# A change to a kernel

A Trainium2 kernel in raw Bass. Each change is traced through the code before it is run; then its result is given, and at the end why.

## The inputs

From the reference program:

~~~python
D_MODEL = 1024
BATCH = 1
SEQ = 512
DEPTH = 1
N_META = 16
BLOCK_Q = 128
A_HEADS = 8
A_HEAD_DIM = 64
A_WIDTH = A_HEADS * A_HEAD_DIM
IDX_HEADS = 8
IDX_DIM = 64
TOPK_MAX = 256
B_HEADS = 8
B_NOPE = 64
B_ROPE = 32
B_V = 64
B_WIDTH = B_HEADS * B_V
Q_LORA = 256
KV_LORA = 128
ROPE_THETA = 10000.0
REL_BUCKETS = 32
REL_MAX_DIST = 128
D_MIX = A_WIDTH + B_WIDTH
IN_SPLITS = (
    A_WIDTH,
    A_WIDTH,
    A_WIDTH,
    A_WIDTH,
    IDX_HEADS * IDX_DIM,
    IDX_DIM,
    IDX_HEADS,
    Q_LORA,
    KV_LORA,
    B_ROPE,
    B_WIDTH,
)
D_IN = sum(IN_SPLITS)
IN_OFFSETS = tuple(int(v) for v in np.cumsum(IN_SPLITS)[:-1])
ALPHA = (2.0 * DEPTH) ** 0.25
BETA = (8.0 * DEPTH) ** -0.25
LN_EPS = 1e-5
RMS_EPS = 1e-6
NEG = float(np.finfo(np.float32).min)
kernel_name = "hymba_dsa_mla_deepnorm"
_drawn_inputs = setup_inputs
def setup_inputs(seed: int = 0) -> dict:
    key = jax.random.key(seed)
    ks = jax.random.split(key, 16)
    f32 = jnp.float32
    nrm = lambda k, shape: jax.random.normal(k, shape, dtype=f32)
    return {
        "x": nrm(ks[0], (BATCH, SEQ, D_MODEL)),
        "meta_tokens": nrm(ks[1], (N_META, D_MODEL)),
        "ln_emb_g": 1.0 + 0.02 * nrm(ks[2], (D_MODEL,)),
        "ln_emb_b": 0.02 * nrm(ks[3], (D_MODEL,)),
        "w_in": nrm(ks[4], (DEPTH, D_MODEL, D_IN)) * D_MODEL ** -0.5,
        "w_uq": nrm(ks[5], (DEPTH, Q_LORA, B_HEADS * (B_NOPE + B_ROPE))) * Q_LORA ** -0.5,
        "q_norm_g": 1.0 + 0.02 * nrm(ks[6], (DEPTH, Q_LORA)),
        "w_ukv": nrm(ks[7], (DEPTH, KV_LORA, B_HEADS * (B_NOPE + B_V))) * KV_LORA ** -0.5,
        "kv_norm_g": 1.0 + 0.02 * nrm(ks[8], (DEPTH, KV_LORA)),
        "rel_bias": 0.2 * nrm(ks[9], (REL_BUCKETS, A_HEADS)),
        "w_out": nrm(ks[10], (DEPTH, D_MIX, D_MODEL)) * (D_MIX ** -0.5) * BETA,
        "ln_post_g": 1.0 + 0.02 * nrm(ks[11], (DEPTH, D_MODEL)),
        "ln_post_b": 0.02 * nrm(ks[12], (DEPTH, D_MODEL)),
    }
def setup_inputs(seed=0):
    import zlib
    import numpy as np
    out = dict(_drawn_inputs(seed))
    spreads = {}
    factors = {'ln_emb_g': 2.732,
     'ln_emb_b': 2.824,
     'q_norm_g': 8.0,
     'kv_norm_g': 8.0,
     'rel_bias': 8.0,
     'ln_post_g': 2.829,
     'ln_post_b': 2.887}
    for name, (base, spread) in spreads.items():
        noise = np.random.default_rng([zlib.crc32(name.encode()), seed]).standard_normal(out[name].shape)
        drawn = base * np.exp(spread * noise) if base else spread * noise
        out[name] = __import__('jax').numpy.asarray(drawn.astype(out[name].dtype))
    for name, factor in factors.items():
        out[name] = (out[name] * factor).astype(out[name].dtype)
    return out
~~~

## The kernel

This version passes the check below. Parts that the changes do not touch are left out, as marked.

~~~python
import math
from contextlib import ExitStack
import concourse.bass as bass
import concourse.mybir as mybir
import numpy as np
F32 = mybir.dt.float32
F32R = mybir.dt.float32r
BF16 = mybir.dt.bfloat16
ALU = mybir.AluOpType
ACT = mybir.ActivationFunctionType
AX_X = mybir.AxisListType.X
P = 128
D = 1024
DC = D // P
META = 16
NQ = 512
T = META + NQ
QT = NQ // P
TILES = [(4, META), (0, P), (1, P), (2, P), (3, P)]
HEADS = 8
HD = 64
PAIRS = HEADS // 2
ROPE = 32
QL = 256
KVL = 128
TOPK = 128
PICKED = TOPK - META
ROUNDS = PICKED // 8
SWAP = [*range(16, 32), *range(16)]
BUCKETS = 32
ALPHA = 2.0 ** 0.25
LN_EPS = 1e-5
RMS_EPS = 1e-6
SCALE_A = HD ** -0.5
SCALE_B = (HD + ROPE) ** -0.5
SCALE_W = HEADS ** -0.5
MASKED = float(2.0 ** 100)
FUTURE = -1e38
TAKEN = -3.4e38
QA, KA, VA, GA, QI, KI, WI, CQ, CKV, KPE, GB = 0, 512, 1024, 1536, 2048, 2560, 2624, 2632, 2888, 3016, 3048
CHUNKS = [(128 * j, min(128, T - 128 * j)) for j in range(5)]
NK = [META + 128 * (i + 1) for i in range(QT)]
POFF = [0, 144, 416, 816]
PW = 1344
SOFF = [800, 0, 1024, 272]
UNITS = [[3, 1, 0], [2]]
CO = [0, 512, 912, 1184, 1328]
IOFF = [896, 1024, 512, 0]
IW = 1280
VECW = 656
RING = 4
RAW = 3
BLOCKS = [("cq", 0), ("cq", 1), ("ckv", 0), ("kk", 0), ("qi", 0), ("qi", 1), ("gate", 0), ("gate", 1), ("qi", 2),
# ... lines 54 to 58 left out
EXTRA = [("out", 4), ("out", 5)]
NB = {b: n for n, b in enumerate(BLOCKS)}
UPQ = [(("uv", 0), 4), (("uqk", 2), 0), (("uqk", 2), 2), (("uqk", 2), 4)]
UPK = [(("uv", 0), 6), (("uv", 0), 7), (("uqk", 2), 6), (("uqk", 2), 7)]
SLOT, PREV = [], []
# ... lines 64 to 73 left out
LOW_BY_DVE = [b in (("out", 0), ("out", 2), ("out", 4)) for b in BLOCKS]
HIGH_BY_DVE = [b in (("cq", 0), ("cq", 1)) for b in BLOCKS]
def last_reader(b):
    kind, n = BLOCKS[b]
    return {"ckv": ("ckv", 0, 1), "kk": ("kk", 0, 1),
            "uqpe": ("qpe", 1, 0), "uv": ("kn", 1, 1), "uqk": ("kn", 3, 1), "va": ("va", n // 2, 4),
            "ka": ("ka", n, 1), "out": ("out", n, 3)}.get(kind, (kind, n, 0))
def schedule():
    order, loaded = [], [0]
    def need(block, extra=0):
        while loaded[0] < len(BLOCKS) and (loaded[0] <= NB[block] or extra):
            prev = PREV[loaded[0]]
            if (prev is not None and ("J",) + last_reader(prev) not in order
                    or BLOCKS[loaded[0]] in EXTRA and ("S", 2 * HEADS - 1) not in order):
                assert loaded[0] > NB[block], (block, BLOCKS[prev])
                break
            extra -= loaded[0] > NB[block]
            order.append(("W", loaded[0]))
            loaded[0] += 1
    def job(kind, n=0, m=0, extra=1):
        block = {"cq": ("cq", 1), "ckv": ("ckv", 0), "kk": ("kk", 0), "qpe": ("uqpe", 0), "uv": ("uv", 0),
                 "qn": UPQ[n % PAIRS][0], "kn": UPK[n % PAIRS][0], "va": ("va", 2 * n + 1)}.get(kind, (kind, n))
        need(block)
        order.append(("J", kind, n, m))
        need(block, extra)
# ... lines 99 to 118 left out
    def pick(count):
        for _ in range(min(count, len(halves))):
            order.append(("TOPK", *halves.pop(0)))
# ... lines 122 to 132 left out
            order.append(("KPE",))
        if h in (3, 4):
            order.append(("CAST", h - 3))
    job("qpe", 1)
    pick(2)
    job("gate", 6)
    need(BLOCKS[0], 2)
    pick(5)
    job("uv", 0, 0, extra=0)
    job("uv", 0, 1, extra=0)
    job("gate", 7, extra=0)
    job("uv", 0, 2, extra=0)
    job("uv", 0, 3, extra=0)
    order.append(("ZERO",))
    job("qn", 0, extra=0)
    job("kn", 0, 0, extra=0)
    job("kn", 0, 1, extra=0)
    job("uv", 0, 4, extra=0)
    order.append(("QPE", 0))
    pick(3)
    job("va", 0, 0)
    va = [(g, t) for g in range(2) for t in range(5)][1:]
    outs = [(g, t) for g in range(4) for t in range(QT)]
# ... lines 156 to 224 left out
ORDER = schedule()
JOBS = [s[1:] for s in ORDER if s[0] == "J"]
NJ = {j: n for n, j in enumerate(JOBS)}
EMPTY = {"cq": (1, 0), "ckv": (1, 0), "kk": (4, 2), "qi": (1, 1), "gate": (1, 0), "qpe": (0, 2), "uv": (1, 0),
         "qn": (1, 1), "kn": (1, 1), "va": (1, 0), "qa": (2, 2), "ka": (4, 4), "out": (0, 1), "tq": (2, 0)}
BY_ACT, BY_DVE = [0], [0]
for _j in JOBS:
    BY_ACT.append(BY_ACT[-1] + EMPTY[_j[0]][0])
    BY_DVE.append(BY_DVE[-1] + EMPTY[_j[0]][1])
BLOCK_OF = {"cq": lambda n, m: [("cq", 0), ("cq", 1)], "ckv": lambda n, m: [("ckv", 0)],
# ... lines 235 to 237 left out
MIXED = [s[1] for s in ORDER if s[0] == "MIX"]
LAST_JOB = [NJ[last_reader(_b)] for _b in range(len(BLOCKS))]
LAST_IN_JOB = max(n for n, j in enumerate(JOBS) if j[0] not in ("out", "tq"))
TOPK_HALF = [(3,), (0, 1, 2)]
def build(nc, x, meta, ln_emb_g, ln_emb_b, rel_bias, ln_post_g, ln_post_b, weights, gains, onehot, cos_t,
          sin_t, out):
    vec_dram = nc.dram_tensor("bias_vector", (HEADS, VECW), F32, kind="Internal").ap()
    bias_dram = nc.dram_tensor("bias_by_distance", (HEADS, P, VECW), F32, kind="Internal").ap()
    ctx = ExitStack()
    with ctx:
        def sb(name, shape, dt=F32, into=None):
            return (into or ctx).enter_context(nc.sbuf_tensor(name, shape, dt))
        def sem(name):
            return ctx.enter_context(nc.semaphore(name))
# ... lines 252 to 257 left out
        pr = sb("pr", [P, 2, PW])
# ... lines 259 to 262 left out
            iw = sb("iw", [P, IW], into=first)
            tmp = sb("tmp", [P, 2, NQ], into=first)
        mbh = sb("mbh", [P, 4, NQ], F32R)
        mbl = sb("mbl", [P, 4, NQ], F32R)
        pad_m = sb("pad_m", [P, 768])
# ... lines 268 to 270 left out
        identb = sb("identb", [P, P], BF16)
        causal = sb("causal", [P, 144], BF16)
        wi = sb("wi", [P, QT, HEADS])
        top8 = sb("top8", [P, QT, 8])
        st = sb("st", [P, 5, 2, 6])
        st4 = sb("st4", [P, 4, 6])
        mv = sb("mv", [P, 5, 2])
# ... lines 278 to 287 left out
        eps_ln = sb("eps_ln", [P, 1])
        eps_rms = sb("eps_rms", [P, 1])
        with ExitStack() as latent:
            k_b = sb("k_b", [96, 2, T], into=latent)
            q_b = sb("q_b", [96, 2, NQ], into=latent)
            cqh = sb("cqh", [P, 2, NQ], F32R, latent)
            cql = sb("cql", [P, 2, NQ], F32R, latent)
            ckh = sb("ckh", [P, T], F32R, latent)
            ckl = sb("ckl", [P, T], F32R, latent)
            qpe = sb("qpe", [P, 2, NQ], into=latent)
            cos_sb = sb("cos_sb", [P, T], into=latent)
            sin_sb = sb("sin_sb", [P, T], into=latent)
        with ExitStack() as output:
            wxh = sb("wxh", [P, DC, 2 * P], F32R, output)
            wxl = sb("wxl", [P, DC, 2 * P], F32R, output)
        sparse = ctx.enter_context(ExitStack())
        bias = sb("bias", [P, HEADS, T], into=sparse)
        ks = sb("ks", [P, 2, 2, T], F32R, sparse)
        pad = sb("pad", [P, 1152], into=sparse)
        with ExitStack() as index:
            ki = sb("ki", [P, 2, T], F32R, index)
            ci = sb("ci", [P, NQ], into=index)
# ... lines 310 to 316 left out
        post_g, post_b = pr[:, 0, 0:D], pr[:, 1, 0:D]
        oh_sb = iw[0:BUCKETS, 0:VECW]
        vec_sb = mix[0:HEADS, 0:2, :].rearrange("p a n -> p (a n)")[:, 0:VECW]
        ps_s = ctx.enter_context(nc.psum_tensor("ps_s", [P, 1536], F32))
        ps_t = ctx.enter_context(nc.psum_tensor("ps_t", [P, 1024], F32))
        ps_o = ctx.enter_context(nc.psum_tensor("ps_o", [P, 512], F32))
        ps_j = ctx.enter_context(nc.psum_tensor("ps_j", [P, 2, 512], F32))
# ... lines 324 to 332 left out
        qpe_in = sem("qpe_in")
# ... lines 334 to 359 left out
        job_act = sem("job_act")
        job_dve = sem("job_dve")
        rope_t = sem("rope_t")
        ss_mm = sem("ss_mm")
# ... lines 364 to 371 left out
        i_add = sem("i_add")
        topk = [sem("topk_long"), sem("topk_short")]
        masked = sem("masked")
# ... lines 375 to 387 left out
        bn_s = sem("bn_s")
        eps = sem("eps")
        kp = sem("kp")
        squared = sem("squared")
        rope_m = sem("rope_m")
        def hbank(c):
            return (ps_s[:, 512:1024], ps_o[:, :], ps_t[:, 512:1024], ps_s[:, 1024:1536])[c % 4]
        def ibank(h, u):
            w = (512, 512, 256)[u]
            if h % 2 == 0:
                return ps_s[:, 512 * u:512 * u + w]
            return ps_o[:, 0:w] if u == 2 else ps_t[:, 512 * u:512 * u + w]
        def vec_bank(n):
            return (ps_s[0:HEADS, 0:512], ps_t[0:HEADS, P:P + VECW - 512])[n]
        def mixed(low_, c):
            if c < 4:
                return (hl if low_ else hh)[:, c, 0:NQ]
            return (mbl if low_ else mbh)[:, c - 4, :]
        def cells(buf, b):
            kind = BLOCKS[b][0]
            rows = 4 if kind == "uqpe" else DC
            cols = {"kk": HD + ROPE + HEADS}.get(kind, P)
            return buf[:, 0:rows, 0:cols]
        def raw_of(b):
            return cells(raw[:, b % RAW, :, :], b)
        def ring_of(high, b):
            buf, slot = (wh if high else wl), SLOT[b]
            if slot >= RING:
                buf, slot = (wxh if high else wxl), slot - RING
            return cells(buf[:, :, slot * P:slot * P + P], b)
        def low_made(eng, b):
            eng.wait_ge(w_low, max(LOW_BY_DVE[:b + 1].count(False), 2))
            if any(LOW_BY_DVE[:b + 1]):
                eng.wait_ge(w_low_dve, LOW_BY_DVE[:b + 1].count(True))
        def slot_free(eng, b):
            if PREV[b] is not None:
                eng.wait_ge(job_mm, LAST_JOB[PREV[b]] + 1)
            if SLOT[b] >= RING:
                eng.wait_ge(s_min, 8 * HEADS)
        def high_made(eng, b):
            if HIGH_BY_DVE[b]:
                eng.wait_ge(w_high_dve, HIGH_BY_DVE[:b + 1].count(True))
            else:
                eng.wait_ge(w_high, HIGH_BY_DVE[:b + 1].count(False))
        def low_part(eng, b, done):
            high_made(eng, b)
            slot_free(eng, b)
            eng.tensor_tensor(ring_of(False, b), raw_of(b), ring_of(True, b).bitcast(F32),
                              ALU.subtract).then_inc(done, 1)
        def high_part(act, b):
            act.wait_ge(raw_in[b % RAW], 16 * (b // RAW + 1))
            slot_free(act, b)
            act.activation(ring_of(True, b), raw_of(b), ACT.Copy).then_inc(w_high, 1)
        def q_free(act, kind, n):
            if kind == "qi" and n >= 2:
                act.wait_ge(i_mm, 3 * (n - 1))
            if kind == "qa":
                act.wait_ge(i_mm, 3 * PAIRS)
                if n >= 2:
                    act.wait_ge(s_mm, 2 * (HEADS + 2 * n - 2))
        def k_free(act, n):
            if n:
                act.wait_ge(s_mm, 2 * (HEADS + 2 * n))
            else:
                act.wait_ge(s_mm, 2 * HEADS)
                act.wait_ge(job_mm, NJ["kn", PAIRS - 1, 1] + 1)
                act.wait_ge(rope_t, 2)
                act.wait_ge(low_dve, 3)
                act.wait_ge(kp, 5)
                act.wait_ge(qpe_in, 32 * PAIRS)
        block = ctx.enter_context(nc.Block())
        @block.sync
# ... lines 460 to 488 left out
        def _(pool):
# ... lines 490 to 503 left out
            for stage, *arg in ORDER:
# ... lines 505 to 514 left out
                elif stage == "RES":
# ... lines 516 to 520 left out
                    else:
                        pool.wait_ge(res_done, 2 * t + 1)
                        pool.tensor_tensor(res[:, t, :], res[:, t, :], emb_b, ALU.add).then_inc(res_done, 1)
                elif stage == "KPE":
                    k0, k1 = k_b[HD:HD + ROPE, 0, :], k_b[HD:HD + ROPE, 1, :]
                    low_made(pool, max(x[1] for x in ORDER[:ORDER.index(("KPE",))] if x[0] == "W"))
                    pool.wait_ge(res_done, 2 * QT)
                    pool.wait_ge(kp, 1)
                    pool.wait_ge(tab_in, 32)
                    pool.tensor_tensor(k1, k1, cos_sb[HD:HD + ROPE, :], ALU.mult).then_inc(kp, 1)
                    pool.tensor_tensor(k0, k0, sin_sb[HD:HD + ROPE, :], ALU.mult).then_inc(kp, 1)
                    pool.wait_ge(kp, 3)
                    pool.tensor_tensor(k0, k0, k1, ALU.add).then_inc(kp, 1)
                    pool.wait_ge(kp, 4)
                    pool.tensor_copy(k1, k0).then_inc(kp, 1)
                    pool.wait_ge(kp, 5)
                elif stage == "ZERO":
                    pool.wait_ge(res_done, 2 * QT)
                    for k in range(2):
# ... lines 540 to 558 left out
        def _(act):
            def spread_bias(h):
                src = bass.AP(bias_dram.tensor, h * P * VECW, [[VECW - 1, P], [1, T]])
                act.dma_start(bias[:, h, :], src).then_inc(bias_in[h], 16)
# ... lines 563 to 585 left out
            for stage, *arg in ORDER:
# ... lines 587 to 589 left out
                elif stage == "J":
# ... lines 591 to 599 left out
                    elif kind == "kk":
                        for v in range(2):
                            act.activation(ki[HD * v:HD * v + HD, 0, 264 * m:264 * m + 264], bank[0:HD, 0:264],
                                           ACT.Copy).then_inc(job_act, 1)
                        act.activation(k_b[HD:HD + ROPE, 1, 264 * m:264 * m + 264], bank[HD:HD + ROPE, 0:264],
                                       ACT.Copy).then_inc(job_act, 1)
                        a, b = (META, 0) if m == 0 else (0, 264 - META)
                        act.activation(wit[:, b:b + 264 - a], bank[HD + ROPE:HD + ROPE + HEADS, a:264],
                                       ACT.Copy).then_inc(job_act, 1)
                    elif kind == "qi":
                        q_free(act, kind, n)
# ... lines 611 to 620 left out
                    elif kind == "uv":
                        r = CHUNKS[m][1]
                        act.activation(v_b[0:r, m, :], bank[0:r, :], ACT.Copy).then_inc(job_act, 1)
                    elif kind == "qn":
                        if n:
                            act.wait_ge(s_mm, 4 * n)
                        act.activation(q_b[0:HD, 0, :], bank[0:HD, :], ACT.Copy, scale=-SCALE_B).then_inc(job_act, 1)
                    elif kind == "kn":
                        if n:
                            act.wait_ge(s_mm, 4 * n)
                        act.activation(k_b[0:HD, 0, 264 * m:264 * m + 264], bank[0:HD, 0:264],
                                       ACT.Copy).then_inc(job_act, 1)
                    elif kind == "va":
                        r = CHUNKS[m][1]
                        if n == 0 and m == 0:
# ... lines 636 to 645 left out
                    elif kind == "ka":
                        k_free(act, n)
                        for e in range(2):
                            for v in range(2):
                                act.activation(ks[HD * v:HD * v + HD, e, v, 264 * m:264 * m + 264],
                                               bank[HD * e:HD * e + HD, 0:264], ACT.Copy).then_inc(job_act, 1)
                elif stage == "QPE":
                    n = arg[0]
                    act.wait_ge(rope_t, n // 2 + 1)
                    if n:
                        act.wait_ge(s_mm, 4 * n)
                    for e in range(2):
                        r = 32 * ((2 * n + e) % 4)
                        act.dma_start(q_b[HD:HD + 32, e, :], qpe[r:r + 32, n // 2, :]).then_inc(qpe_in, 16)
                elif stage == "BIAS":
                    act.wait_ge(rep_out, 16)
                    act.wait_ge(s_mm, 2 * HEADS)
                    act.wait_ge(job_mm, NJ["kn", PAIRS - 1, 1] + 1)
                    act.wait_ge(rope_t, 2)
                    act.wait_ge(low_dve, 3)
                    act.wait_ge(kp, 5)
                    act.wait_ge(qpe_in, 32 * PAIRS)
                    spread_bias(0)
                elif stage == "VEC":
# ... lines 670 to 702 left out
                elif stage == "X":
                    g = arg[0]
                    k = g % 2
                    for n, i in enumerate(UNITS[0] + UNITS[1]):
# ... lines 707 to 710 left out
                            act.wait_ge(r_done, 2 * (g - 1))
                        if n == 0 and g < 2:
                            act.wait_ge(i_add, 4 * HEADS)
                        dst = pr[:, k, POFF[i]:POFF[i] + NK[i]]
                        src = ps_s[:, SOFF[i]:SOFF[i] + NK[i]] if g < HEADS else dst
                        act.activation(dst, src, ACT.Exp, bias=mn[:, k, n:n + 1], scale=-1.0,
                                       accum_out=den[:, k, n:n + 1]).then_inc(e_done, 1)
# ... lines 718 to 743 left out
        def _(dve):
# ... lines 745 to 789 left out
            for stage, *arg in ORDER:
# ... lines 791 to 793 left out
                elif stage == "J":
# ... lines 795 to 818 left out
                    elif kind == "qa":
                        for e in range(2):
                            dve.wait_ge(job_act, BY_ACT[j] + e + 1)
                            dve.scalar_tensor_tensor(out=qs[HD:P, n % 2, e, :], in0=bank[HD * e:HD * e + HD, :],
                                                     scalar=-SCALE_A,
                                                     in1=qs[0:HD, n % 2, e, :].bitcast(F32),
                                                     op0=ALU.mult, op1=ALU.subtract).then_inc(job_dve, 1)
                    elif kind == "qpe":
                        dve.wait_ge(tab_in, 32)
                        dve.wait_ge(normed, 3)
                        if n:
                            dve.wait_ge(rope_t, n)
                        dve.stream_shuffle(tmp[:, 1, :], bank, SWAP).then_inc(job_dve, 1)
                        dve.scalar_tensor_tensor(out=tmp[:, 0, :], in0=bank, scalar=-SCALE_B, in1=cos_sb[:, META:T],
                                                 op0=ALU.mult, op1=ALU.mult).then_inc(job_dve, 1)
                        dve.wait_ge(job_dve, BY_DVE[j + 1])
                        dve.scalar_tensor_tensor(out=tmp[:, 1, :], in0=tmp[:, 1, :], scalar=-SCALE_B,
                                                 in1=sin_sb[:, META:T], op0=ALU.mult, op1=ALU.mult).then_inc(rope_m, 1)
                        dve.wait_ge(rope_m, n + 1)
                        dve.tensor_tensor(qpe[:, n, :], tmp[:, 0, :], tmp[:, 1, :], ALU.add).then_inc(rope_t, 1)
                    elif kind == "qn":
                        if n:
                            dve.wait_ge(s_mm, 4 * n)
                        dve.tensor_scalar(q_b[0:HD, 1, :], bank[HD:P, :], -SCALE_B, None, ALU.mult).then_inc(job_dve, 1)
                    elif kind == "kn":
                        if n:
                            dve.wait_ge(s_mm, 4 * n)
                        dve.tensor_copy(k_b[0:HD, 1, 264 * m:264 * m + 264], bank[HD:P, 0:264]).then_inc(job_dve, 1)
                    elif kind == "ka":
                        s = slice(264 * m, 264 * m + 264)
                        for e in range(2):
# ... lines 850 to 855 left out
                    elif kind == "out":
# ... lines 857 to 862 left out
                        else:
                            dve.wait_ge(job_dve, BY_DVE[NJ["out", n - 4, m] + 1])
                            dve.tensor_tensor(y, y, bank[:, 0:256], ALU.add).then_inc(job_dve, 1)
                elif stage == "SWAP":
                    dve.wait_ge(job_act, BY_ACT[NJ["kk", 0, 1] + 1])
                    dve.stream_shuffle(k_b[HD:HD + ROPE, 0, :], k_b[HD:HD + ROPE, 1, :], SWAP).then_inc(kp, 1)
                elif stage == "NORM":
                    n = arg[0]
                    dve.wait_ge(root, (6, 8)[n])
# ... lines 872 to 882 left out
                elif stage == "I":
# ... lines 884 to 888 left out
                    for n, (i, u) in enumerate([(3, 0), (2, 1), (0, 1), (1, 2)]):
# ... lines 890 to 894 left out
                        dve.scalar_tensor_tensor(out=iw[:, s], in0=ibank(h, u)[:, a:a + P * (i + 1)], scalar=wi[:, i, h:h + 1],
                                                 in1=iw[:, s] if h else ci[:, NQ - P * (i + 1):NQ],
                                                 op0=ALU.mult, op1=ALU.add).then_inc(i_add, 1)
                elif stage == "TOPK":
                    r, half = arg
                    tiles, done = TOPK_HALF[half], topk[half]
                    if r == 0:
                        dve.wait_ge(i_add, 4 * HEADS)
                    for n, i in enumerate(tiles):
                        if r:
                            dve.wait_ge(done, len(tiles) * (2 * r - 1) + n + 1)
                        dve.max(top8[:, i, :], iw[:, IOFF[i]:IOFF[i] + P * (i + 1)]).then_inc(done, 1)
                    for n, i in enumerate(tiles):
                        a = iw[:, IOFF[i]:IOFF[i] + P * (i + 1)]
                        dve.wait_ge(done, len(tiles) * 2 * r + n + 1)
                        dve.match_replace(out=a, in_to_replace=top8[:, i, :], in_values=a,
                                          imm_value=TAKEN).then_inc(done, 1)
                elif stage == "MASK":
                    for half in range(2):
                        dve.wait_ge(topk[half], 2 * len(TOPK_HALF[half]) * ROUNDS)
                    for i in range(QT):
                        dve.tensor_scalar(mask[:, POFF[i] + META:POFF[i] + NK[i]],
                                          iw[:, IOFF[i]:IOFF[i] + P * (i + 1)], TAKEN, MASKED, ALU.is_gt,
                                          ALU.mult).then_inc(masked, 1)
                    dve.wait_ge(masked, QT)
                    dve.tensor_tensor(mask[:, 0:144], mask[:, 0:144], causal[:, :], ALU.add).then_inc(masked, 1)
                elif stage == "S":
                    g = arg[0]
# ... lines 923 to 1019 left out
        def _(pe):
# ... lines 1021 to 1033 left out
            def spread(c):
                for t in range(QT):
                    last = pe.transpose(hbank(c)[:, t * P:(t + 1) * P], res[:, t, c * P:(c + 1) * P], ident[:, :])
                last.then_inc(x_t, 1)
# ... lines 1038 to 1041 left out
            def passes(dst, weights, states, rows, flip=False, ready=None, part=(True, True)):
                (wa, wb), (ha, hb) = weights, states
                n, count = 0, 3 * len(rows)
                for r in rows:
                    if ready:
                        ready(r)
                    for w, h in ((wa, ha), (wa, hb), (wb, ha)):
                        a, b = (h(r), w(r)) if flip else (w(r), h(r))
                        last = pe.matmul(dst, a, b, start=n == 0 and part[0], stop=n == count - 1 and part[1])
                        n += 1
                return last
            def both(high, low_, f):
                return (lambda r: f(high, r)), (lambda r: f(low_, r))
            def output_part(n, m, start, end):
                high, low_, s = wh, wl, SLOT[NB["out", n]] * P
                if s >= RING * P:
                    high, low_, s = wxh, wxl, s - RING * P
                base = 4 if n < 4 else 0
                def ready(i):
                    pe.wait_ge(mix_h, MIXED.index(base + i) + 1)
                    pe.wait_ge(mix_l, MIXED.index(base + i) + 1)
                dst = ps_j[:, NJ["out", n, m] % 2, 0:256].rearrange("p (a n) -> p a n", a=2)
                return passes(dst, both(high, low_, lambda x, i: x[:, 2 * i:2 * i + 2, s:s + P]),
                              both(False, True, lambda x, i: mixed(x, base + i)[:, m * P:m * P + P]), range(start, end),
                              flip=True, ready=ready if n in (0, 4, 5) and m == 0 else None, part=(start == 0, end == 4))
            for stage, *arg in ORDER:
# ... lines 1068 to 1202 left out
                elif stage == "S":
# ... lines 1204 to 1206 left out
                    if g < HEADS and e == 0:
                        n = NJ["kn", p, 1] + 1
                        pe.wait_ge(job_act, BY_ACT[n])
                        pe.wait_ge(job_dve, BY_DVE[n])
                        pe.wait_ge(qpe_in, 32 * (p + 1))
                        if p == 0:
                            pe.wait_ge(kp, 5)
                    if g >= HEADS and e == 0:
                        n = max(NJ["ka", p, 1], NJ["qa", p, 0]) + 1
                        pe.wait_ge(job_act, BY_ACT[n])
                        pe.wait_ge(job_dve, BY_DVE[n])
                        if p == 0:
                            pe.wait_ge(masked, QT + 1)
                    for u, tiles in enumerate(UNITS):
# ... lines 1221 to 1226 left out
                        for i in tiles:
                            for a, b in ([(0, 240), (240, 528)] if i == 3 else [(0, NK[i])]):
                                dst = ps_s[:, SOFF[i] + a:SOFF[i] + b]
                                if g < HEADS:
                                    c0 = NK[i] - 144
                                    pe.matmul(dst, q_b[:, e, i * P:(i + 1) * P], k_b[:, e, a:b], start=True,
                                              stop=b <= c0)
                                    if b > c0:
                                        lo = max(a, c0)
                                        last = pe.matmul(ps_s[:, SOFF[i] + lo:SOFF[i] + b], identb[:, :],
# ... lines 1237 to 1291 left out
    for b, (kind, n) in enumerate(BLOCKS):
# ... lines 1293 to 1296 left out
        elif kind in ("uqpe", "uv", "uqk"):
# ... lines 1298 to 1315 left out
def tables():
    half = BUCKETS // 2
    k = np.arange(VECW)
    dist = np.maximum(np.where(k <= T, NK[-1] - P - k, NK[-1] - P + VECW - k), 0)
    far = half + (np.log(np.maximum(dist, 1).astype(np.float32) / np.float32(half))
                  / np.float32(math.log(128 / half)) * np.float32(BUCKETS - half)).astype(np.int32)
    bucket = np.where(dist < half, dist, np.minimum(far, BUCKETS - 1))
    onehot = (np.arange(BUCKETS)[:, None] == bucket[None, :]).astype(np.float32)
    freq = np.float32(10000.0) ** (-np.arange(0, ROPE, 2, dtype=np.float32) / np.float32(ROPE))
    ang = np.arange(T, dtype=np.float32)[None, :] * freq.astype(np.float32)[:, None]
    cos, sin = np.cos(ang), np.sin(ang)
    return onehot, np.tile(np.concatenate([cos, cos]), (4, 1)), np.tile(np.concatenate([-sin, sin]), (4, 1))
NAMES = ["x", "meta_tokens", "ln_emb_g", "ln_emb_b", "rel_bias", "ln_post_g", "ln_post_b"]
def kernel(**inputs):
# ... lines 1330 to 1339 left out
    args = [nc.dram_tensor(n, a.shape, mybir.dt.from_np(a.dtype), kind="ExternalInput").ap()
            for n, a in arrays.items()]
    out = nc.dram_tensor("out", (1, NQ, D), F32, kind="ExternalOutput").ap()
# ... lines 1343 to 1346 left out
~~~

## The check

Each version is built for the chip and then run in the instruction-level simulator with its race detector on. The run must end, and the outputs must be finite and agree with the reference within bounds. A version can fail by a data race, a semaphore race, a deadlock, NaN or inf, wrong values, a read of memory that it has not written, or a refusal by the build. The simulator fills memory that was never written with NaN and refuses most reads of bytes that still belong to an earlier tile. The race detector takes semaphore waits and drains, with what follows from them, as order. Queue order serves between TensorE's matmuls and transposes, except in the row-tile case below; on another engine it does not order a compute instruction's write after an earlier compute instruction's read, whatever the distance. It also counts as data races, when nothing orders them, two engines on one PSUM bank and 32-partition quadrant, reads included; two matmuls from different row tiles of one tiling mode into one bank and quadrant; and two Pool instructions in which different Q7 cores both read or both write the same 16 partitions, the cores being counted from each operand's start partition. A wait on an engine's compute instruction covers its earlier compute instructions. Most reads of SBUF or PSUM bytes last written under another tensor's name are refused, padding included.

## Change 1, to the kernel above

~~~diff
--- before.py
+++ after.py
@@ -133,14 +133,21 @@
             order.append(("KPE",))
         if h in (3, 4):
             order.append(("CAST", h - 3))
+        if h == 5:
+            order.append(("KROWS",))
+    order += [("ROPEH", 0), ("ROPEL", 0), ("FLIP",)]
     job("qpe", 1)
     pick(2)
-    job("gate", 6)
-    need(BLOCKS[0], 2)
-    pick(5)
+    job("gate", 6, extra=0)
+    order.append(("ROPED", 0))
+    pick(3)
     job("uv", 0, 0, extra=0)
     job("uv", 0, 1, extra=0)
+    order += [("ROPEH", 1), ("ROPEL", 1)]
+    need(BLOCKS[0], 2)
+    pick(3)
     job("gate", 7, extra=0)
+    order += [("ROPED", 1), ("QPE", 0)]
     job("uv", 0, 2, extra=0)
     job("uv", 0, 3, extra=0)
     order.append(("ZERO",))
@@ -148,8 +155,7 @@
     job("kn", 0, 0, extra=0)
     job("kn", 0, 1, extra=0)
     job("uv", 0, 4, extra=0)
-    order.append(("QPE", 0))
-    pick(3)
+    pick(4)
     job("va", 0, 0)
     va = [(g, t) for g in range(2) for t in range(5)][1:]
     outs = [(g, t) for g in range(4) for t in range(QT)]
@@ -226,7 +232,7 @@
 JOBS = [s[1:] for s in ORDER if s[0] == "J"]
 NJ = {j: n for n, j in enumerate(JOBS)}
 EMPTY = {"cq": (1, 0), "ckv": (1, 0), "kk": (4, 2), "qi": (1, 1), "gate": (1, 0), "qpe": (0, 2), "uv": (1, 0),
-         "qn": (1, 1), "kn": (1, 1), "va": (1, 0), "qa": (2, 2), "ka": (4, 4), "out": (0, 1), "tq": (2, 0)}
+         "qn": (2, 2), "kn": (2, 2), "va": (1, 0), "qa": (2, 2), "ka": (4, 4), "out": (0, 1), "tq": (2, 0)}
 BY_ACT, BY_DVE = [0], [0]
 for _j in JOBS:
     BY_ACT.append(BY_ACT[-1] + EMPTY[_j[0]][0])
@@ -238,9 +244,13 @@
 MIXED = [s[1] for s in ORDER if s[0] == "MIX"]
 LAST_JOB = [NJ[last_reader(_b)] for _b in range(len(BLOCKS))]
 LAST_IN_JOB = max(n for n, j in enumerate(JOBS) if j[0] not in ("out", "tq"))
-TOPK_HALF = [(3,), (0, 1, 2)]
+DROP_ROUNDS = (P - PICKED) // 8
+TOPK_HALF = [lambda r: (3,), lambda r: (0, 1, 2) if r < DROP_ROUNDS else (1, 2)]
+def topk_count(r, half):
+    return 2 * sum(len(TOPK_HALF[half](n)) for n in range(r))
 def build(nc, x, meta, ln_emb_g, ln_emb_b, rel_bias, ln_post_g, ln_post_b, weights, gains, onehot, cos_t,
           sin_t, out):
+    rope_dram = nc.dram_tensor("rope_rows", (HEADS, ROPE, 2, NQ), F32, kind="Internal").ap()
     vec_dram = nc.dram_tensor("bias_vector", (HEADS, VECW), F32, kind="Internal").ap()
     bias_dram = nc.dram_tensor("bias_by_distance", (HEADS, P, VECW), F32, kind="Internal").ap()
     ctx = ExitStack()
@@ -288,13 +298,14 @@
         eps_ln = sb("eps_ln", [P, 1])
         eps_rms = sb("eps_rms", [P, 1])
         with ExitStack() as latent:
-            k_b = sb("k_b", [96, 2, T], into=latent)
-            q_b = sb("q_b", [96, 2, NQ], into=latent)
+            k_b = sb("k_b", [96, 2, 2, T], F32R, latent)
+            with ExitStack() as scratch:
+                kpe = sb("kpe", [96, 2, T], into=scratch)
+            q_b = sb("q_b", [96, 2, 2, NQ], F32R, latent)
             cqh = sb("cqh", [P, 2, NQ], F32R, latent)
             cql = sb("cql", [P, 2, NQ], F32R, latent)
             ckh = sb("ckh", [P, T], F32R, latent)
             ckl = sb("ckl", [P, T], F32R, latent)
-            qpe = sb("qpe", [P, 2, NQ], into=latent)
             cos_sb = sb("cos_sb", [P, T], into=latent)
             sin_sb = sb("sin_sb", [P, T], into=latent)
         with ExitStack() as output:
@@ -303,7 +314,7 @@
         sparse = ctx.enter_context(ExitStack())
         bias = sb("bias", [P, HEADS, T], into=sparse)
         ks = sb("ks", [P, 2, 2, T], F32R, sparse)
-        pad = sb("pad", [P, 1152], into=sparse)
+        pad = sb("pad", [P, 1984], into=sparse)
         with ExitStack() as index:
             ki = sb("ki", [P, 2, T], F32R, index)
             ci = sb("ci", [P, NQ], into=index)
@@ -317,6 +328,9 @@
         post_g, post_b = pr[:, 0, 0:D], pr[:, 1, 0:D]
         oh_sb = iw[0:BUCKETS, 0:VECW]
         vec_sb = mix[0:HEADS, 0:2, :].rearrange("p a n -> p (a n)")[:, 0:VECW]
+        k0, k1 = kpe[HD:HD + ROPE, 0, :], kpe[HD:HD + ROPE, 1, :]
+        drop = pad_m[:, 0:P]
+        drop_back = bass.AP(drop.tensor, drop.offset + P - 1, [drop.ap[0], [-1, P]])
         ps_s = ctx.enter_context(nc.psum_tensor("ps_s", [P, 1536], F32))
         ps_t = ctx.enter_context(nc.psum_tensor("ps_t", [P, 1024], F32))
         ps_o = ctx.enter_context(nc.psum_tensor("ps_o", [P, 512], F32))
@@ -388,6 +402,12 @@
         bn_s = sem("bn_s")
         eps = sem("eps")
         kp = sem("kp")
+        kr_act = sem("kr_act")
+        kr_dve = sem("kr_dve")
+        rope_h = sem("rope_h")
+        rope_l = sem("rope_l")
+        rope_out = [sem("rope_out0"), sem("rope_out1")]
+        flipped = sem("flipped")
         squared = sem("squared")
         rope_m = sem("rope_m")
         def hbank(c):
@@ -453,7 +473,7 @@
                 act.wait_ge(job_mm, NJ["kn", PAIRS - 1, 1] + 1)
                 act.wait_ge(rope_t, 2)
                 act.wait_ge(low_dve, 3)
-                act.wait_ge(kp, 5)
+                act.wait_ge(kr_dve, 2)
                 act.wait_ge(qpe_in, 32 * PAIRS)
         block = ctx.enter_context(nc.Block())
         @block.sync
@@ -522,7 +542,6 @@
                         pool.wait_ge(res_done, 2 * t + 1)
                         pool.tensor_tensor(res[:, t, :], res[:, t, :], emb_b, ALU.add).then_inc(res_done, 1)
                 elif stage == "KPE":
-                    k0, k1 = k_b[HD:HD + ROPE, 0, :], k_b[HD:HD + ROPE, 1, :]
                     low_made(pool, max(x[1] for x in ORDER[:ORDER.index(("KPE",))] if x[0] == "W"))
                     pool.wait_ge(res_done, 2 * QT)
                     pool.wait_ge(kp, 1)
@@ -532,8 +551,6 @@
                     pool.wait_ge(kp, 3)
                     pool.tensor_tensor(k0, k0, k1, ALU.add).then_inc(kp, 1)
                     pool.wait_ge(kp, 4)
-                    pool.tensor_copy(k1, k0).then_inc(kp, 1)
-                    pool.wait_ge(kp, 5)
                 elif stage == "ZERO":
                     pool.wait_ge(res_done, 2 * QT)
                     for k in range(2):
@@ -601,7 +618,7 @@
                         for v in range(2):
                             act.activation(ki[HD * v:HD * v + HD, 0, 264 * m:264 * m + 264], bank[0:HD, 0:264],
                                            ACT.Copy).then_inc(job_act, 1)
-                        act.activation(k_b[HD:HD + ROPE, 1, 264 * m:264 * m + 264], bank[HD:HD + ROPE, 0:264],
+                        act.activation(k1[:, 264 * m:264 * m + 264], bank[HD:HD + ROPE, 0:264],
                                        ACT.Copy).then_inc(job_act, 1)
                         a, b = (META, 0) if m == 0 else (0, 264 - META)
                         act.activation(wit[:, b:b + 264 - a], bank[HD + ROPE:HD + ROPE + HEADS, a:264],
@@ -624,12 +641,15 @@
                     elif kind == "qn":
                         if n:
                             act.wait_ge(s_mm, 4 * n)
-                        act.activation(q_b[0:HD, 0, :], bank[0:HD, :], ACT.Copy, scale=-SCALE_B).then_inc(job_act, 1)
+                        for e in range(2):
+                            act.activation(q_b[0:HD, 0, e, :], bank[HD * e:HD * e + HD, :], ACT.Copy,
+                                           scale=-SCALE_B).then_inc(job_act, 1)
                     elif kind == "kn":
                         if n:
                             act.wait_ge(s_mm, 4 * n)
-                        act.activation(k_b[0:HD, 0, 264 * m:264 * m + 264], bank[0:HD, 0:264],
-                                       ACT.Copy).then_inc(job_act, 1)
+                        for e in range(2):
+                            act.activation(k_b[0:HD, 0, e, 264 * m:264 * m + 264], bank[HD * e:HD * e + HD, 0:264],
+                                           ACT.Copy).then_inc(job_act, 1)
                     elif kind == "va":
                         r = CHUNKS[m][1]
                         if n == 0 and m == 0:
@@ -649,21 +669,39 @@
                             for v in range(2):
                                 act.activation(ks[HD * v:HD * v + HD, e, v, 264 * m:264 * m + 264],
                                                bank[HD * e:HD * e + HD, 0:264], ACT.Copy).then_inc(job_act, 1)
+                elif stage == "KROWS":
+                    act.wait_ge(kp, 4)
+                    for e in range(2):
+                        act.activation(k_b[HD:HD + ROPE, 0, e, :], k0, ACT.Copy).then_inc(kr_act, 1)
+                elif stage == "ROPEH":
+                    n = arg[0]
+                    act.wait_ge(rope_t, n + 1)
+                    act.activation(pr[:, 1, 512 * n:512 * n + 512].bitcast(F32R), pr[:, 0, 512 * n:512 * n + 512],
+                                   ACT.Copy).then_inc(rope_h, 1)
+                elif stage == "ROPED":
+                    n = arg[0]
+                    act.wait_ge(rope_h, n + 1)
+                    act.wait_ge(rope_l, n + 1)
+                    for v in range(2):
+                        act.dma_start(rope_dram[4 * n:4 * n + 4, :, v, :],
+                                      pr[:, 1 - v, 512 * n:512 * n + 512]).then_inc(rope_out[n], 16)
                 elif stage == "QPE":
                     n = arg[0]
-                    act.wait_ge(rope_t, n // 2 + 1)
+                    act.wait_ge(rope_out[n // 2], 32)
+                    if n == 0:
+                        act.wait_ge(kr_act, 2)
+                        act.wait_ge(kr_dve, 2)
                     if n:
                         act.wait_ge(s_mm, 4 * n)
                     for e in range(2):
-                        r = 32 * ((2 * n + e) % 4)
-                        act.dma_start(q_b[HD:HD + 32, e, :], qpe[r:r + 32, n // 2, :]).then_inc(qpe_in, 16)
+                        act.dma_start(q_b[HD:HD + ROPE, :, e, :].bitcast(F32), rope_dram[2 * n + e]).then_inc(qpe_in, 16)
                 elif stage == "BIAS":
                     act.wait_ge(rep_out, 16)
                     act.wait_ge(s_mm, 2 * HEADS)
                     act.wait_ge(job_mm, NJ["kn", PAIRS - 1, 1] + 1)
                     act.wait_ge(rope_t, 2)
                     act.wait_ge(low_dve, 3)
-                    act.wait_ge(kp, 5)
+                    act.wait_ge(kr_dve, 2)
                     act.wait_ge(qpe_in, 32 * PAIRS)
                     spread_bias(0)
                 elif stage == "VEC":
@@ -711,6 +749,8 @@
                             act.wait_ge(r_done, 2 * (g - 1))
                         if n == 0 and g < 2:
                             act.wait_ge(i_add, 4 * HEADS)
+                            act.wait_ge(rope_out[0], 32)
+                            act.wait_ge(rope_out[1], 32)
                         dst = pr[:, k, POFF[i]:POFF[i] + NK[i]]
                         src = ps_s[:, SOFF[i]:SOFF[i] + NK[i]] if g < HEADS else dst
                         act.activation(dst, src, ACT.Exp, bias=mn[:, k, n:n + 1], scale=-1.0,
@@ -826,6 +866,8 @@
                     elif kind == "qpe":
                         dve.wait_ge(tab_in, 32)
                         dve.wait_ge(normed, 3)
+                        dve.wait_ge(squared, 4)
+                        dve.wait_ge(ss_mm, 2)
                         if n:
                             dve.wait_ge(rope_t, n)
                         dve.stream_shuffle(tmp[:, 1, :], bank, SWAP).then_inc(job_dve, 1)
@@ -835,15 +877,23 @@
                         dve.scalar_tensor_tensor(out=tmp[:, 1, :], in0=tmp[:, 1, :], scalar=-SCALE_B,
                                                  in1=sin_sb[:, META:T], op0=ALU.mult, op1=ALU.mult).then_inc(rope_m, 1)
                         dve.wait_ge(rope_m, n + 1)
-                        dve.tensor_tensor(qpe[:, n, :], tmp[:, 0, :], tmp[:, 1, :], ALU.add).then_inc(rope_t, 1)
+                        dve.tensor_tensor(pr[:, 0, 512 * n:512 * n + 512], tmp[:, 0, :], tmp[:, 1, :], ALU.add).then_inc(rope_t, 1)
                     elif kind == "qn":
                         if n:
                             dve.wait_ge(s_mm, 4 * n)
-                        dve.tensor_scalar(q_b[0:HD, 1, :], bank[HD:P, :], -SCALE_B, None, ALU.mult).then_inc(job_dve, 1)
+                        for e in range(2):
+                            dve.wait_ge(job_act, BY_ACT[j] + e + 1)
+                            dve.scalar_tensor_tensor(out=q_b[0:HD, 1, e, :], in0=bank[HD * e:HD * e + HD, :], scalar=-SCALE_B,
+                                                     in1=q_b[0:HD, 0, e, :].bitcast(F32), op0=ALU.mult,
+                                                     op1=ALU.subtract).then_inc(job_dve, 1)
                     elif kind == "kn":
                         if n:
                             dve.wait_ge(s_mm, 4 * n)
-                        dve.tensor_copy(k_b[0:HD, 1, 264 * m:264 * m + 264], bank[HD:P, 0:264]).then_inc(job_dve, 1)
+                        s = slice(264 * m, 264 * m + 264)
+                        for e in range(2):
+                            dve.wait_ge(job_act, BY_ACT[j] + e + 1)
+                            dve.tensor_tensor(k_b[0:HD, 1, e, s], bank[HD * e:HD * e + HD, 0:264],
+                                              k_b[0:HD, 0, e, s].bitcast(F32), ALU.subtract).then_inc(job_dve, 1)
                     elif kind == "ka":
                         s = slice(264 * m, 264 * m + 264)
                         for e in range(2):
@@ -865,7 +915,20 @@
                             dve.tensor_tensor(y, y, bank[:, 0:256], ALU.add).then_inc(job_dve, 1)
                 elif stage == "SWAP":
                     dve.wait_ge(job_act, BY_ACT[NJ["kk", 0, 1] + 1])
-                    dve.stream_shuffle(k_b[HD:HD + ROPE, 0, :], k_b[HD:HD + ROPE, 1, :], SWAP).then_inc(kp, 1)
+                    dve.stream_shuffle(k0, k1, SWAP).then_inc(kp, 1)
+                elif stage == "KROWS":
+                    for e in range(2):
+                        dve.wait_ge(kr_act, e + 1)
+                        dve.tensor_tensor(k_b[HD:HD + ROPE, 1, e, :], k0, k_b[HD:HD + ROPE, 0, e, :].bitcast(F32),
+                                          ALU.subtract).then_inc(kr_dve, 1)
+                elif stage == "ROPEL":
+                    n = arg[0]
+                    dve.wait_ge(rope_h, n + 1)
+                    s = slice(512 * n, 512 * n + 512)
+                    dve.tensor_tensor(pr[:, 0, s].bitcast(F32R), pr[:, 0, s], pr[:, 1, s], ALU.subtract).then_inc(rope_l, 1)
+                elif stage == "FLIP":
+                    dve.wait_ge(i_add, 4 * HEADS)
+                    dve.tensor_scalar(drop_back, iw[:, IOFF[0]:IOFF[0] + P], -1.0, None, ALU.mult).then_inc(flipped, 1)
                 elif stage == "NORM":
                     n = arg[0]
                     dve.wait_ge(root, (6, 8)[n])
@@ -897,25 +960,27 @@
                                                  op0=ALU.mult, op1=ALU.add).then_inc(i_add, 1)
                 elif stage == "TOPK":
                     r, half = arg
-                    tiles, done = TOPK_HALF[half], topk[half]
+                    tiles, done = TOPK_HALF[half](r), topk[half]
                     if r == 0:
                         dve.wait_ge(i_add, 4 * HEADS)
+                        dve.wait_ge(flipped, 1)
                     for n, i in enumerate(tiles):
+                        a = iw[:, IOFF[i]:IOFF[i] + P * (i + 1)] if i else drop
                         if r:
-                            dve.wait_ge(done, len(tiles) * (2 * r - 1) + n + 1)
-                        dve.max(top8[:, i, :], iw[:, IOFF[i]:IOFF[i] + P * (i + 1)]).then_inc(done, 1)
+                            dve.wait_ge(done, topk_count(r, half) - len(TOPK_HALF[half](r - 1)) + TOPK_HALF[half](r - 1).index(i) + 1)
+                        dve.max(top8[:, i, :], a).then_inc(done, 1)
                     for n, i in enumerate(tiles):
-                        a = iw[:, IOFF[i]:IOFF[i] + P * (i + 1)]
-                        dve.wait_ge(done, len(tiles) * 2 * r + n + 1)
+                        a = iw[:, IOFF[i]:IOFF[i] + P * (i + 1)] if i else drop
+                        dve.wait_ge(done, topk_count(r, half) + n + 1)
                         dve.match_replace(out=a, in_to_replace=top8[:, i, :], in_values=a,
                                           imm_value=TAKEN).then_inc(done, 1)
                 elif stage == "MASK":
                     for half in range(2):
-                        dve.wait_ge(topk[half], 2 * len(TOPK_HALF[half]) * ROUNDS)
+                        dve.wait_ge(topk[half], topk_count(ROUNDS, half))
                     for i in range(QT):
                         dve.tensor_scalar(mask[:, POFF[i] + META:POFF[i] + NK[i]],
-                                          iw[:, IOFF[i]:IOFF[i] + P * (i + 1)], TAKEN, MASKED, ALU.is_gt,
-                                          ALU.mult).then_inc(masked, 1)
+                                          iw[:, IOFF[i]:IOFF[i] + P * (i + 1)] if i else drop_back, TAKEN, MASKED,
+                                          ALU.is_gt if i else ALU.is_le, ALU.mult).then_inc(masked, 1)
                     dve.wait_ge(masked, QT)
                     dve.tensor_tensor(mask[:, 0:144], mask[:, 0:144], causal[:, :], ALU.add).then_inc(masked, 1)
                 elif stage == "S":
@@ -1210,7 +1275,7 @@
                         pe.wait_ge(job_dve, BY_DVE[n])
                         pe.wait_ge(qpe_in, 32 * (p + 1))
                         if p == 0:
-                            pe.wait_ge(kp, 5)
+                            pe.wait_ge(kr_dve, 2)
                     if g >= HEADS and e == 0:
                         n = max(NJ["ka", p, 1], NJ["qa", p, 0]) + 1
                         pe.wait_ge(job_act, BY_ACT[n])
@@ -1229,8 +1294,9 @@
                                 dst = ps_s[:, SOFF[i] + a:SOFF[i] + b]
                                 if g < HEADS:
                                     c0 = NK[i] - 144
-                                    pe.matmul(dst, q_b[:, e, i * P:(i + 1) * P], k_b[:, e, a:b], start=True,
-                                              stop=b <= c0)
+                                    for n, (x, y) in enumerate(((0, 0), (1, 0), (0, 1))):
+                                        last = pe.matmul(dst, q_b[:, x, e, i * P:(i + 1) * P], k_b[:, y, e, a:b],
+                                                         start=n == 0, stop=n == 2 and b <= c0)
                                     if b > c0:
                                         lo = max(a, c0)
                                         last = pe.matmul(ps_s[:, SOFF[i] + lo:SOFF[i] + b], identb[:, :],
~~~

### Trace

1. Hunks in order.
 - Schedule: adds KROWS, ROPEH, ROPEL, FLIP and ROPED; moves QPE 0 and the picks.
 - EMPTY: qn and kn become (2, 2).
 - TOPK_HALF: lambdas, with topk_count and DROP_ROUNDS = (128-112)/8 = 2.
 - Memory: rope_dram [8,32,2,512]; k_b and q_b become F32R high/low; kpe is scratch under q_b; qpe goes; pad becomes 1984.
 - drop = pad_m[:, 0:128], with drop_back its reverse.
 - Semaphores: kr_act, kr_dve, rope_h, rope_l, rope_out[2], flipped.
 - Pool: the copy and the fifth kp increment go.
 - Act: kk's rope rows go to k1; splits qn and kn; KROWS, ROPEH, ROPED, QPE; X waits.
 - DVE: rope result into pr, low parts, FLIP, reverse top-k for tile 0, mask.
 - PE: kr_dve wait and three F32R matmuls.

2. Are the new job counts right? For qn, act increments job_act twice and DVE waits `BY_ACT[j] + e + 1`, so 1 then 2 past the base. DVE also increments twice. EMPTY (2, 2) agrees, and kn is identical. On the PSUM bank, DVE e=0 reads partitions 0-63 while act e=1 may read 64-127. Those are different quadrants, which the Trainium skill's PSUM page allows at the same time. DVE e=1 waits for act's second read. Closed.

3. High and low arithmetic. Act writes round(-S·bank); DVE computes bank·(-S) minus that. kn computes bank minus high. PE adds (0,0), (1,0), (0,1) with start only at n == 0. For i=3, range (0,240) has c0=384, so stop falls at n == 2. For (240,528) the causal matmul closes the group. Contraction is 96 rows in the three products. The products are the intended ones.

4. kp now gives SWAP 1, two products 3, add 4. KROWS waits `act.wait_ge(kp, 4)`. The printed waits for 5 in k_free, BIAS and PE all became kr_dve 2, and kr_dve 2 needs both act copies. Both KROWS inputs start at partition 64. No printed wait for 5 survives.

5. Can q_b overwrite kpe too early? kpe uses only partitions 64-95 at the bytes of q_b's start (4224 of 8192). qn writes partitions 0-63. The DMA into rows 64-95 follows `act.wait_ge(kr_act, 2)` and `act.wait_ge(kr_dve, 2)`. Pool's reads precede kp 4. These lines order the reuse.

6. Latent bytes: k_b 8448, q_b 8192, cqh and cql 8192, ckh and ckl 4224, cos and sin 4224, total 33280. Sparse: bias 16896, ks 8448, pad 7936, total 33280. The new pad exactly covers the closed latent group, so ki does not slide over it. Growth from 29952 is 3328 bytes; the whole SBUF total cannot be formed because declarations are left out.

7. Rope round trip. DVE writes pr[:,0] and increments rope_t; act makes pr[:,1] high and increments rope_h; DVE replaces pr[:,0] by low after rope_h. `pr[:, 1 - v, ...]` stores high at v=0 and low at v=1. Partition 32·k+r goes to head 4n+k, row r, which is what q_b reads for head 2n+e. The source is [128,512], the target [4,32,512], with equal counts and strides that merge (32·1024 = 32768). The Trainium skill does not say whether the builder wants equal shapes. QPE waits for the full 32, and X waits for both outputs before reusing pr. `squared` 4 and `ss_mm` 2 guard older scratch use.

8. Top-k counts. Half 1: r=1 waits 6-3+index+1 = 4, 5, 6. r=2 has tiles (1,2): 12-3+1+1 = 11 for tile 1 and 12 for tile 2. r=3 waits 16-2+index+1 = 15, 16. The final count is 2·(3·2+2·12)=60, and half 0 gives 28. MASK waits these. Each max is behind the earlier replacement of its tile.

9. Selection meaning. Negation makes FUTURE +1e38, so the 16 largest are the 16 lowest originals. Reversed storage makes the first match the highest index, so ties are dropped from the back. Dropped values equal TAKEN and `ALU.is_le` masks them. The remaining 112 are the picked ones, so the arithmetic of tile 0 holds while drop keeps its bytes.

10. Does anything else own drop's bytes? `iw` and `tmp` are allocated `into=first`, with tmp last. mbh, mbl and pad_m come after that group closes, as sparse does after latent, so they start at its base. mbh is bytes 0-8191, mbl 8192-16383, pad_m 16384-19455. drop is 16384-16895.

11. Where is tmp? Call the size of first F; tmp is F-4096 to F-1. What comes before `iw` is in left-out lines, so F is not printed. A pad_m of 3072 bytes has a use only if F exceeds 16384, and it must reach F, so F is at most 19456. Over that range tmp starts at or below 15360 and ends past 16384, so drop overlaps it. At F = 19456, drop is exactly tmp[:, 0, 256:384]. Only a pad_m that is needless slack would avoid this; the old sparse pad did have 896 spare bytes.

12. Run the order. FLIP writes drop, then `job("qpe", 1)` follows, then `pick(2)`. The qpe job writes all of `tmp[:, 0, :]` and `tmp[:, 1, :]`. TOPK (0,1) then executes `dve.max(top8[:, i, :], a)` with i=0 and a=drop. Its `flipped` wait proves that FLIP completed, not that the value survived. The bytes were last written under tmp, and such a read is refused.

13. Is a race met sooner? FLIP follows ROPEL 0, whose rope_h wait descends from rope_t 1, so the first rope job's tmp reads are finished. The tmp write after FLIP is a write after a write, with no read of drop between. match_replace would later write drop, but the max reads drop before it. The refused read stands first.

14. Ranking: drop in pad_m under live tmp is the main fault, resting on pad_m serving as real padding of the first group. The rope shape and hidden pr users are weaker doubts with no printed failure. The forecast is a read of bytes that belong to another tensor.

Verdict before the run: it reads memory that it has not written, or goes out of bounds (chance of passing: 36 in 100).

### Result

The version failed with a data race.

~~~text
RaceCondition: Single-core race (core 0)
WRITE(tmp) without proper synchronization with prior op WRITE(pad_m) which is DVE instruction #106, but this WRITE is only synchronized with DVE instructions through #104.
Prior Instruction I-1441 : DVE TensorScalarPtr wait:S[i_add]>=32 out=[dt.float32@pad_m_set+127:[[768, 128], [-1, 128]]] in=[dt.float32@iw_set+896:[[1280, 128], [1, 128]], -1] op0=AluOpType.mult reverse0=False op1=AluOpType.bypass reverse1=False apply_transpose=False is_tensor_scalar_addr=False is_scalar_tensor_tensor=False is_tensor_tensor_scan=False negate_second_output=False  update:S[flipped]++1
Current Instruction I-1449 : DVE TensorScalarPtr out=[dt.float32@tmp_set:[[1024, 128], [1, 512]]] in=[dt.float32@ps_j_set+512:[[1024, 128], [1, 512]], -0.10206207261596575, dt.float32@cos_sb_set+16:[[528, 128], [1, 512]]] op0=AluOpType.mult reverse0=False op1=AluOpType.mult reverse1=False apply_transpose=False is_tensor_scalar_addr=False is_scalar_tensor_tensor=True is_tensor_tensor_scan=False negate_second_output=False  update:S[job_dve]++1
~~~

## Trying a fix

Steps 11 and 12 found this: I-1441 is FLIP writing `drop_back`; I-1449 is rope job 1's cosine product into `tmp[:, 0, :]`. Ordering reaches DVE #104, FLIP is #106; step 13 wrongly excused that write-after-write. FLIP must follow the job and await `rope_t` 2.

~~~diff
--- before.py
+++ after.py
@@ -136,6 +136,7 @@
         if h == 5:
             order.append(("KROWS",))
-    order += [("ROPEH", 0), ("ROPEL", 0), ("FLIP",)]
+    order += [("ROPEH", 0), ("ROPEL", 0)]
     job("qpe", 1)
+    order.append(("FLIP",))
     pick(2)
     job("gate", 6, extra=0)
@@ -928,4 +929,5 @@
                     dve.tensor_tensor(pr[:, 0, s].bitcast(F32R), pr[:, 0, s], pr[:, 1, s], ALU.subtract).then_inc(rope_l, 1)
                 elif stage == "FLIP":
+                    dve.wait_ge(rope_t, 2)
                     dve.wait_ge(i_add, 4 * HEADS)
                     dve.tensor_scalar(drop_back, iw[:, IOFF[0]:IOFF[0] + P], -1.0, None, ALU.mult).then_inc(flipped, 1)
~~~

The second increment of `rope_t` comes from the addition that reads `tmp` last in the printed code, so FLIP then follows every rope access and still precedes `pick(2)`. The wait is on earlier DVE work, so it closes no cycle, and no count or space total changes. What remains is a left-out later use of `tmp`, or a fault further on, in the scores or the mask, which the early stop hid. A pass is more likely than not. Chance of passing: 69 in 100.

The patched version passed the check.

The run confirms the new place for FLIP together with its wait on `rope_t` 2; neither hunk was run alone, nor was the patched version run on a chip. The patch cures the fault: drop is now filled after the rope job has finished with tmp. It gives up FLIP's freedom to run before that job. The pass also answers the forecast's worry about a left-out later use of `tmp`.

## Why change 1 failed

The rule comes from the check's statement: race order needs a semaphore wait or drain, and Vector queue order does not count here. Before the change no printed line wrote pad_m, and the rope jobs' uses of `tmp` were ordered among themselves by `rope_t`.

The wait on `rope_t` ahead of the failing write covers the first rope job's addition, which comes before FLIP, and no wait there names `flipped`. Such a wait alone would have silenced the message and still lost the data. While drop lies on tmp's bytes, FLIP has to come after the job.

A chip would be harmed as well. If the two writes land in issue order, the rope write covers FLIP's scores before `dve.max` reads them, because every TOPK stands behind `flipped` and no pick stands between FLIP and `job("qpe", 1)`. Tile 0 would drop keys by rope values. This follows from the code and was not run.

The trace in hindsight. Step 13 went wrong. It dismissed the pair as "a write after a write, with no read of drop between", assuming that two writes by one engine need no order. No line supports that. The race stands at the second Vector write of `job("qpe", 1)`, before any read of drop could be refused. Step 14 and the verdict inherit the error, since they forecast the read and not the race.

Steps 10 to 12 found the true overlap, the order of events and the lost value. The placement at `tmp[:, 0, 256:384]` fits the message: the earlier shuffle into `tmp[:, 1, :]` was not reported, the write of `tmp[:, 0, :]` was. Step 12's statement that `pick(2)` takes half (0, 1) rests on an unprinted list, but some later pick must read drop.

The refused read was never reached in the failing run. In the patched version FLIP is the last to write those bytes before the top-k reads them, so its cause is gone too. The other recounted sums, 33280 bytes and the top-k values 60 and 28, hold.

To carry over. When a value is parked in a padding tensor laid over a closed group, list every later write to that group's tensors. Test each against the parked write as a write-write pair that a wait or drain must order, on the same Vector queue too, before looking for a bad read. A write of another tensor over the parked bytes that comes between the parking and the value's last read loses the value even when it is ordered, so there the parking or that write has to move.
